# A change to a kernel

A Trainium2 kernel in Tile. Each change is traced through the code before it is run; then its result is given, and at the end why.

## The inputs

From the reference program:

~~~python
D_MODEL = 2048
BATCH = 1
SEQ = 256
DEPTH = 2
GRID_W = 64
N_MIXERS = 2
HEAD_DIM = 128
A_HEADS = 16
A_KV_HEADS = 4
ROPE_THETA = 10000.0
A_Q_BLOCK = 128
A_QKV_WIDTH = (A_HEADS + 2 * A_KV_HEADS) * HEAD_DIM
B_GROUPS = ((128, 1), (512, 4), (2048, 16))
B_HEADS_PER_GROUP = 8
B_Q_BLOCK = 64
B_WIDTH = len(B_GROUPS) * B_HEADS_PER_GROUP * HEAD_DIM
B_QKV_WIDTH = 3 * B_WIDTH
REL_BUCKETS = 32
REL_MAX_DISTANCE = 1024
D_FF = 5632
CONV_WIDTH = 3
EPS = 1e-6
NEG_INF = -1e30
N_A_LAYERS = (DEPTH + 1) // 2
N_B_LAYERS = DEPTH // 2
kernel_name = "hybrid_axial_gqa_dilated_convffn_encoder"
_drawn_inputs = setup_inputs
def setup_inputs(seed: int = 0) -> dict:
    key = jax.random.key(seed)
    ks = jax.random.split(key, 16)
    f32 = jnp.float32
    nrm = lambda k, shape, sc: jax.random.normal(k, shape, f32) * sc
    return {
        "x": jax.random.normal(ks[0], (BATCH, SEQ, D_MODEL), f32),
        "a_w_qkv": nrm(ks[1], (N_A_LAYERS, D_MODEL, A_QKV_WIDTH), D_MODEL ** -0.5),
        "a_w_o": nrm(ks[2], (N_A_LAYERS, A_HEADS * HEAD_DIM, D_MODEL), (A_HEADS * HEAD_DIM) ** -0.5),
        "a_q_gain": 1.0 + nrm(ks[3], (N_A_LAYERS, HEAD_DIM), 0.02),
        "a_k_gain": 1.0 + nrm(ks[4], (N_A_LAYERS, HEAD_DIM), 0.02),
        "b_w_qkv": nrm(ks[5], (N_B_LAYERS, D_MODEL, B_QKV_WIDTH), D_MODEL ** -0.5),
        "b_w_o": nrm(ks[6], (N_B_LAYERS, B_WIDTH, D_MODEL), B_WIDTH ** -0.5),
        "rel_bias": nrm(ks[7], (REL_BUCKETS, len(B_GROUPS) * B_HEADS_PER_GROUP), 0.5),
        "mix_norm": 1.0 + nrm(ks[8], (DEPTH, D_MODEL), 0.02),
        "ffn_norm": 1.0 + nrm(ks[9], (DEPTH, D_MODEL), 0.02),
        "w_up": nrm(ks[10], (DEPTH, D_MODEL, 2 * D_FF), D_MODEL ** -0.5),
        "conv_w": nrm(ks[11], (DEPTH, CONV_WIDTH, 2 * D_FF), CONV_WIDTH ** -0.5),
        "conv_b": nrm(ks[12], (DEPTH, 2 * D_FF), 0.01),
        "w_down": nrm(ks[13], (DEPTH, D_FF, D_MODEL), D_FF ** -0.5),
        "final_norm": 1.0 + nrm(ks[14], (D_MODEL,), 0.02),
    }
def setup_inputs(seed=0):
    import zlib
    import numpy as np
    out = dict(_drawn_inputs(seed))
    spreads = {}
    factors = {'a_q_gain': 8.0,
     'a_k_gain': 8.0,
     'mix_norm': 8.0,
     'conv_b': 5.507,
     'final_norm': 21.625,
     'ffn_norm': 4.929,
     'rel_bias': 3.565}
    for name, (base, spread) in spreads.items():
        noise = np.random.default_rng([zlib.crc32(name.encode()), seed]).standard_normal(out[name].shape)
        drawn = base * np.exp(spread * noise) if base else spread * noise
        out[name] = __import__('jax').numpy.asarray(drawn.astype(out[name].dtype))
    for name, factor in factors.items():
        out[name] = (out[name] * factor).astype(out[name].dtype)
    return out
~~~

## The kernel

This version passes the check below.

~~~python
from contextlib import ExitStack
import concourse.bass as bass
import concourse.tile as tile
from concourse import mybir
from concourse._compat import with_exitstack
F32 = mybir.dt.float32
F32R = mybir.dt.float32r
AF = mybir.ActivationFunctionType
ALU = mybir.AluOpType
AX = mybir.AxisListType
P = 128
D = 2048
NT = 256
NKT = D // P
EPS = 1e-6
NPAIR = 11
HALVES = ((0, 6), (6, 11))
SCALE = 128.0 ** -0.5
NRAW, NHL = 3, 3
AHEAD = 30
NWARM = 11
@with_exitstack
def tile_encoder(ctx: ExitStack, tc: tile.TileContext, x, xT, w_a, w_ao, q_gain, k_gain, w_b, w_bo,
                 rel_bias, gains, w_up, conv, w_down, final_norm, rope, ident_c, onehot, out):
    nc = tc.nc
    PS = bass.MemoryType.PSUM
    cpool = ctx.enter_context(tc.tile_pool(name="cpool", bufs=1))
    hpool = ctx.enter_context(tc.tile_pool(name="hpool", bufs=1))
    spool = ctx.enter_context(tc.tile_pool(name="spool", bufs=1))
    small = ctx.enter_context(tc.tile_pool(name="small", bufs=2))
    accp = ctx.enter_context(tc.tile_pool(name="accp", bufs=4, space=PS))
    psp = ctx.enter_context(tc.tile_pool(name="psp", bufs=4, space=PS))
    dpool = ctx.enter_context(tc.tile_pool(name="dpool", bufs=1, space=bass.MemoryType.DRAM))
    ident = cpool.tile([P, P], F32, name="ident")
    gain = cpool.tile([P, 4, NKT], F32, name="gain")
    nc.scalar.dma_start(gain, gains)
    nc.gpsimd.dma_start(ident, ident_c)
    h = hpool.tile([P, 2, D], F32, name="h")
    nhalf = cpool.tile([P, 8], F32, name="nhalf")
    nc.gpsimd.memset(nhalf, -0.5)
    uid = [0]
    def nm(s):
        uid[0] += 1
        return f"{s}_{uid[0]}"
    def ps_tile():
        return psp.tile([P, 512], F32, tag="ps", name=nm("ps"))
    turn = [0]
    def copy(o, i):
        turn[0] ^= 1
        if turn[0]:
            nc.scalar.activation(o, i, AF.Copy)
        else:
            nc.vector.tensor_copy(o, i)
    pending = []
    def start(gen):
        if next(gen, StopIteration) is not StopIteration:
            pending.append(gen)
    def step():
        while pending:
            if next(pending[0], StopIteration) is not StopIteration:
                return
            pending.pop(0)
    def drain():
        while pending:
            step()
    def feed(accs, lhs, wap, first, last, by_m=False, pieces=1):
        raw = spool.tile([P, 4, 512], F32, tag="raw", name=nm("raw"), bufs=NRAW)
        rawf, w = raw.rearrange("p a c -> p (a c)"), 2048 // pieces
        for i in range(pieces):
            nc.sync.dma_start(rawf[:, i * w:(i + 1) * w], wap[:, i * w:(i + 1) * w])
        def mms(order):
            for m, kt in order:
                (wh, wl), j = hls[kt // 2], kt % 2
                xh, xl = lhs[kt]
                st, sp = first and kt == 0, last and kt == 3
                c = slice(m * P, (m + 1) * P)
                nc.tensor.matmul(accs[m], xh[:, c], wh[:, j, :], start=st, stop=False)
                nc.tensor.matmul(accs[m], xh[:, c], wl[:, j, :], start=False, stop=False)
                nc.tensor.matmul(accs[m], xl[:, c], wh[:, j, :], start=False, stop=sp)
        hls = []
        for s in range(2):
            wh = spool.tile([P, 2, 512], F32R, tag="wh", name=nm("wh"), bufs=NHL)
            wl = spool.tile([P, 2, 512], F32R, tag="wl", name=nm("wl"), bufs=NHL)
            r = raw[:, 2 * s:2 * s + 2, :]
            with tc.high_priority(offset=AHEAD):
                nc.scalar.activation(wh, r, AF.Copy)
                nc.vector.tensor_tensor(wl, r, wh.bitcast(F32), ALU.subtract)
            hls.append((wh, wl))
            if not by_m:
                mms([(m, kt) for kt in (2 * s, 2 * s + 1) for m in range(2)])
                step()
        if by_m:
            mms([(m, kt) for m in range(2) for kt in range(4)])
    def new_acc():
        return [accp.tile([P, 512], F32, tag="acc", name=nm("acc")) for _ in range(2)]
    def project(w, n, lhs, kgs, by_m=False):
        accs = new_acc()
        for i, kg in enumerate(kgs):
            end = i == len(kgs) - 1
            feed(accs, [lhs[4 * kg + j] for j in range(4)], w[n, kg], i == 0, end, by_m and end)
        return accs
    def project2(w, n0, n1, lhs, kgs, late, first_done, hook=None):
        a0, a1 = new_acc(), new_acc()
        early = len(kgs) - late
        for k, part in enumerate((range(early), range(early, len(kgs)))):
            if k == 1:
                drain()
            for accs, n in ((a0, n0), (a1, n1)):
                for i in part:
                    kg = kgs[i]
                    if hook is not None:
                        hook(n == n0, kg)
                    feed(accs, [lhs[4 * kg + j] for j in range(4)], w[n, kg], i == 0, i == len(kgs) - 1,
                         pieces=2 if hook is not None and i == 0 and n == n0 else 1)
                if k == 1 and n == n0:
                    first_done(a0)
        return a1
    def split(hi, lo, src):
        if lo is None:
            copy(hi, src)
            return
        nc.scalar.activation(hi, src, AF.Copy)
        nc.vector.tensor_tensor(lo, src, hi.bitcast(F32), ALU.subtract)
    def split_scaled(hi, lo, src, sc):
        nc.scalar.activation(hi, src, AF.Copy, scale=sc)
        if lo is None:
            return
        nc.vector.scalar_tensor_tensor(lo, src, sc, hi.bitcast(F32), ALU.mult, ALU.subtract)
    def mm3(o, lhsT, rhs, ls, rs, start, stop):
        (lh, ll), (rh, rl) = lhsT, rhs
        if ll is None:
            nc.tensor.matmul(o, lh[ls], rh[rs], start=start, stop=stop)
            return
        nc.tensor.matmul(o, lh[ls], rh[rs], start=start, stop=False)
        nc.tensor.matmul(o, lh[ls], rl[rs], start=False, stop=False)
        nc.tensor.matmul(o, ll[ls], rh[rs], start=False, stop=stop)
    def pair_tile(pool, shape, tag, bufs=1, whole=False):
        if whole:
            return pool.tile(shape, F32, tag=tag + "h", name=nm(tag), bufs=bufs), None
        return tuple(pool.tile(shape, F32R, tag=tag + c, name=nm(tag + c), bufs=bufs) for c in "hl")
    def new_slot(kt):
        return (hpool.tile([P, NT], F32R, tag=f"ah{kt}", name=nm("ah")),
                hpool.tile([P, NT], F32R, tag=f"al{kt}", name=nm("al")))
    def new_slots(kts):
        return {kt: new_slot(kt) for kt in kts}
    def sumsq_cols(ss, n, junk):
        for m in range(2):
            nc.scalar.activation(junk(), h[:, m, n * 512:(n + 1) * 512], AF.Square,
                                 accum_out=ss[:, m, n:n + 1])
    def transpose_cols(hT, n, g):
        for kp in range(2):
            if kp:
                yield
            t = ps_tile()
            for j in range(2):
                kt = 4 * n + 2 * kp + j
                for m in range(2):
                    nc.tensor.transpose(t[:, j * NT + m * P:j * NT + (m + 1) * P],
                                        h[:, m, kt * P:(kt + 1) * P], ident)
            for j in range(2):
                kt = 4 * n + 2 * kp + j
                hi = hpool.tile([P, NT], F32R, tag=f"xh{kt}", name=nm("xh"))
                lo = hpool.tile([P, NT], F32R, tag=f"xl{kt}", name=nm("xl"))
                split_scaled(hi, lo, t[:, j * NT:(j + 1) * NT], gain[:, g, kt:kt + 1])
                hT[kt] = (hi, lo)
    def late_transpose(hT, n, g):
        for _ in range(2):
            yield
        yield from transpose_cols(hT, n, g)
    def rsqrt_mean(dst, ss, n):
        w = ss.shape[-1]
        ms = small.tile([P, w], F32, tag="ms", name=nm("ms"))
        nc.vector.tensor_scalar(ms, ss, 1.0 / n, EPS, op0=ALU.mult, op1=ALU.add)
        nc.gpsimd.tensor_tensor(dst, ms, nhalf[:, :w], ALU.pow)
    warm = spool.tile([P, 2, 512], F32R, tag="wl", name="warm", bufs=NHL)
    nc.vector.memset(warm[:, 0, :].bitcast(F32), 0.0)
    wps = ps_tile()
    for _ in range(NWARM):
        nc.tensor.matmul(wps, warm[:, 0, :P], warm[:, 0, :], start=True, stop=True)
    def finish_rstd(ss):
        tot = small.tile([P, 2], F32, tag="tot", name=nm("tot"))
        nc.vector.tensor_reduce(tot, ss, axis=AX.X, op=ALU.add)
        rstd = small.tile([P, 2], F32, tag="rstd", name=nm("rstd"))
        rsqrt_mean(rstd, tot, D)
        return rstd
    def add_residual(accs, n):
        for m in range(2):
            hs = h[:, m, n * 512:(n + 1) * 512]
            nc.vector.tensor_tensor(hs, accs[m], hs, ALU.add)
    def new_ss():
        return small.tile([P, 2, 4], F32, tag="ss", name=nm("ss"))
    def junk_of(pool):
        return lambda: pool.tile([P, 512], F32, tag="junk", name=nm("junk"))
    def ffn(l, hT, ss_in, g_next, last, side=None):
        with tc.tile_pool(name=nm("fpool"), bufs=1) as fp:
            junk = junk_of(fp)
            cw = fp.tile([P, 4, 2 * NPAIR * 4], F32, name=nm("cw"))
            nc.gpsimd.dma_start(cw, conv[l])
            rstd = finish_rstd(ss_in)
            part = small.tile([P, 2], F32, tag="part", name=nm("part"), bufs=1)
            hTn, ss = {}, new_ss()
            if last:
                fin = fp.tile([P, D], F32, name="fin")
                nc.gpsimd.dma_start(fin, final_norm.partition_broadcast(P))
            def up_post(accs, blk, cv, after=None):
                us = []
                for m in range(2):
                    u = fp.tile([P, 512], F32, tag="us", name=nm("us"), bufs=4)
                    nc.scalar.activation(u, accs[m], AF.Copy, scale=rstd[:, m:m + 1])
                    us.append(u)
                yield
                for cp in range(2):
                    yield
                    t = ps_tile()
                    for j in range(2):
                        c = 2 * cp + j
                        for m in range(2):
                            nc.tensor.transpose(t[:, j * NT + m * P:j * NT + (m + 1) * P],
                                                us[m][:, c * P:(c + 1) * P], ident)
                    for j in range(2):
                        c = 2 * cp + j
                        ct = blk * 4 + c
                        s = t[:, j * NT:(j + 1) * NT]
                        o = cv[:, c, :]
                        nc.scalar.activation(o, s, AF.Identity, bias=cw[:, 3, ct:ct + 1],
                                             scale=cw[:, 1, ct:ct + 1])
                        for d0, d1, s0, tap in ((P, NT, 0, 0), (1, P, P, 0), (0, P, P, 2), (P, NT - 1, 1, 2)):
                            nc.vector.scalar_tensor_tensor(o[:, d0:d1], s[:, s0:s0 + d1 - d0],
                                                           cw[:, tap, ct:ct + 1], o[:, d0:d1],
                                                           ALU.mult, ALU.add)
                if after is not None:
                    yield
                    after()
            def glu(cg, cv, slots, k0):
                nc.scalar.activation(cg, cg, AF.Silu)
                nc.vector.tensor_tensor(cg, cg, cv, ALU.mult)
                for c in range(4):
                    hi, lo = slots[k0 + c]
                    split(hi, lo, cg[:, c, :])
            kgs = list(range(4))
            for hf, (p0, p1) in enumerate(HALVES):
                slots = {}
                for p in range(p0, p1):
                    slots.update(new_slots(range(4 * (p - p0), 4 * (p - p0) + 4)))
                    cg, cv = (fp.tile([P, 4, NT], F32, tag=t, name=nm(t), bufs=2) for t in ("cg", "cv"))
                    def after(cg=cg, cv=cv, slots=slots, k0=4 * (p - p0)):
                        glu(cg, cv, slots, k0)
                    if p == 0:
                        va = project2(w_up[l], p, NPAIR + p, hT, kgs, 1,
                                      lambda a, p=p, cg=cg: start(up_post(a, p, cg)))
                    else:
                        start(up_post(project(w_up[l], p, hT, kgs), p, cg))
                        va = project(w_up[l], NPAIR + p, hT, kgs)
                    start(up_post(va, NPAIR + p, cv, after))
                    if p == 1 and side is not None:
                        side()
                def done(accs, n):
                    if hf == 1 and last:
                        for m in range(2):
                            cols = slice(n * 512, (n + 1) * 512)
                            hs = h[:, m, cols]
                            nc.vector.tensor_tensor(hs, accs[m], hs, ALU.add)
                            if n < 3:
                                nc.scalar.activation(junk(), hs, AF.Square, accum_out=ss[:, m, n:n + 1])
                                nc.gpsimd.tensor_tensor(hs, hs, fin[:, cols], ALU.mult)
                            else:
                                nc.vector.scalar_tensor_tensor(junk(), hs, 1.0, hs, ALU.mult, ALU.mult,
                                                               accum_out=ss[:, m, n:n + 1])
                                finish(m)
                        if n == 2:
                            nc.vector.tensor_reduce(part, ss[:, :, :3], axis=AX.X, op=ALU.add)
                            nc.vector.tensor_scalar(part, part, 1.0 / D, EPS, op0=ALU.mult, op1=ALU.add)
                        return
                    add_residual(accs, n)
                    if hf == 1:
                        sumsq_cols(ss, n, junk)
                        start(late_transpose(hTn, n, g_next))
                def finish(m):
                    ms = small.tile([P, 1], F32, tag="ms", name=nm("ms"))
                    nc.vector.tensor_scalar(ms, ss[:, m, 3:4], 1.0 / D, part[:, m:m + 1],
                                            op0=ALU.mult, op1=ALU.add)
                    r = small.tile([P, 1], F32, tag="rstd", name=nm("rstd"))
                    nc.gpsimd.tensor_tensor(r, ms, nhalf[:, :1], ALU.pow)
                    for n in (3, 0, 1, 2):
                        hs = h[:, m, n * 512:(n + 1) * 512]
                        if n == 3:
                            nc.vector.scalar_tensor_tensor(hs, hs, r, fin[:, n * 512:(n + 1) * 512],
                                                           ALU.mult, ALU.mult)
                        elif n == 0 or m == 0:
                            nc.scalar.activation(hs, hs, AF.Copy, scale=r)
                        else:
                            nc.vector.tensor_scalar(hs, hs, r, None, op0=ALU.mult)
                        eng = nc.scalar if m == 1 and n % 2 == 0 else nc.sync
                        eng.dma_start(out.rearrange("(p m) c -> m p c", m=2)[m, :, n * 512:(n + 1) * 512], hs)
                np_ = p1 - p0
                wd = w_down[l][:, p0:p1]
                done(project2(wd, 0, 1, slots, list(range(np_)), 1, lambda a: done(a, 0)), 1)
                for n in (2, 3):
                    done(project(wd, n, slots, list(range(np_)), last and hf == 1 and n == 3), n)
        return hTn, ss
    def out_proj(w, slots, kgs, late, g_next, junk):
        hTn, ss = {}, new_ss()
        def done(accs, n):
            add_residual(accs, n)
            sumsq_cols(ss, n, junk)
            start(late_transpose(hTn, n, g_next))
        done(project2(w, 0, 1, slots, kgs, late, lambda a: done(a, 0)), 1)
        for n in (2, 3):
            done(project(w, n, slots, kgs), n)
        return hTn, ss
    def evac_scaled(pool, accs, rstd, bufs=2):
        o = pool.tile([P, 2, 512], F32, tag="stg", name=nm("stg"), bufs=bufs)
        for m in range(2):
            nc.scalar.activation(o[:, m, :], accs[m], AF.Copy, scale=rstd[:, m:m + 1])
        return o
    def evac_split(pool, accs, rstd, whole=False):
        hi, lo = pair_tile(pool, [P, 2, 512], "v", 1, whole)
        for m in range(2):
            split_scaled(hi[:, m, :], lo if lo is None else lo[:, m, :], accs[m], rstd[:, m:m + 1])
        return hi, lo
    def heads_T(o, s):
        for hp in range(2):
            if hp:
                yield
            t = ps_tile()
            for j in range(2):
                for m in range(2):
                    i = 2 * hp + j
                    nc.tensor.transpose(t[:, j * NT + m * P:j * NT + (m + 1) * P],
                                        s[:, m, i * P:(i + 1) * P], ident)
            hi, lo = (v if v is None else v[:, 2 * hp:2 * hp + 2, :].rearrange("p a c -> p (a c)") for v in o)
            split(hi, lo, t)
    def mixer_a():
        with tc.tile_pool(name="apool", bufs=1) as ap:
            junk = junk_of(ap)
            hT, ss_in = {}, new_ss()
            kgs = list(range(4))
            rp = ap.tile([P, 2, 2, P], F32, name="rp")
            gbs = [ap.tile([P, P], F32, name=f"gb{i}") for i in range(2)]
            tabs = {}
            rstd = []
            def tables():
                nc.sync.dma_start(rp, rope)
                for (nme, g), gb in zip((("k", k_gain), ("q", q_gain)), gbs):
                    nc.sync.dma_start(gb, g.partition_broadcast(P))
                    ct = ap.tile([P, 2, P], F32, name="ct_" + nme)
                    st = ap.tile([P, 2, P], F32, name="st_" + nme)
                    gv = gb.rearrange("p (f e c) -> p f e c", f=2, e=2)
                    for m in range(2):
                        nc.gpsimd.tensor_tensor(ct[:, m, :], rp[:, 0, m, :], gb, ALU.mult)
                        so = st[:, m, :].rearrange("p (f e c) -> p f e c", f=2, e=2)
                        si = rp[:, 1, m, :].rearrange("p (f e c) -> p f e c", f=2, e=2)
                        for e in range(2):
                            nc.gpsimd.tensor_tensor(so[:, :, e, :], si[:, :, e, :], gv[:, :, 1 - e, :], ALU.mult)
                    tabs[nme] = (ct, st)
            def load_xT(n):
                xt = ap.tile([P, 4, NT], F32, tag=("qTh", "qTl", "vh", "vl")[n], name=nm("xt"))
                nc.sync.dma_start(xt, xT[:, 4 * n:4 * n + 4, :])
                for j in range(4):
                    kt = 4 * n + j
                    hT[kt] = (hpool.tile([P, NT], F32R, tag=f"xh{kt}", name=nm("xh")),
                              hpool.tile([P, NT], F32R, tag=f"xl{kt}", name=nm("xl")))
                    split_scaled(*hT[kt], xt[:, j, :], gain[:, 0, kt:kt + 1])
            def load_x(n):
                nc.sync.dma_start(h[:, :, n * 512:(n + 1) * 512],
                                  x[:, n * 512:(n + 1) * 512].rearrange("(p m) c -> p m c", m=2))
                sumsq_cols(ss_in, n, junk)
            def hook(first_block, kg):
                if first_block and kg < 3:
                    load_xT(kg)
                elif first_block:
                    load_x(2)
                    load_x(3)
                    rstd.append(finish_rstd(ss_in))
                elif kg == 0:
                    load_xT(3)
                elif kg == 1:
                    load_x(0)
                    tables()
                elif kg == 2:
                    load_x(1)
            def qk_post(accs, which):
                s = evac_scaled(ap, accs, rstd[0], 1)
                ct, st = tabs[which]
                ssq = small.tile([P, 8], F32, tag="ssq", name=nm("ssq"))
                r = small.tile([P, 8], F32, tag="rqk", name=nm("rqk"), bufs=3)
                ro = ap.tile([P, 2, 512], F32, tag="ro", name=nm("ro"))
                t2 = ap.tile([P, 2, 512], F32, tag="t2", name=nm("t2"))
                sq = ap.tile([P, 2, 512], F32, tag="sq", name=nm("sq"))
                for m in range(2):
                    nc.scalar.activation(sq[:, m, :], accs[m], AF.Square, scale=rstd[0][:, m:m + 1])
                rv, sv = (t.rearrange("p m (a c) -> p m a c", a=4) for t in (ro, s))
                nc.vector.tensor_tensor(rv, sv, ct[:, :, None, :].to_broadcast([P, 2, 4, P]), ALU.mult)
                for m in range(2):
                    t5, s5 = (t[:, m, :].rearrange("p (a f e c) -> p a f e c", a=4, f=2, e=2) for t in (t2, s))
                    st5 = st[:, m, :].rearrange("p (f e c) -> p f e c", f=2, e=2)
                    for e in range(2):
                        nc.gpsimd.tensor_tensor(t5[:, :, :, e, :], s5[:, :, :, 1 - e, :],
                                                st5[:, None, :, e, :].to_broadcast([P, 4, 2, 32]), ALU.mult)
                nc.vector.tensor_tensor(ro, ro, t2, ALU.add)
                nc.vector.tensor_reduce(ssq, sq.rearrange("p m (a c) -> p (m a) c", a=4), axis=AX.X, op=ALU.add)
                rsqrt_mean(r, ssq, P)
                return ro, r
            slots = new_slots(range(16))
            kT = pair_tile(ap, [P, 4, NT], "kT")
            def k_gen(accs):
                ro, rk = qk_post(accs, "k")
                for m in range(2):
                    kv = ro[:, m, :].rearrange("p (a c) -> p a c", a=4)
                    nc.vector.tensor_tensor(kv, kv, rk[:, 4 * m:4 * m + 4, None].to_broadcast([P, 4, P]),
                                            ALU.mult)
                yield
                yield
                yield from heads_T(kT, ro)
            va = project2(w_a, 4, 5, hT, kgs, 1, lambda a: start(k_gen(a)), hook)
            v = evac_split(ap, va, rstd[0])
            def attend(g, accs):
                ro, rq = qk_post(accs, "q")
                nc.vector.tensor_scalar(rq, rq, SCALE, None, op0=ALU.mult)
                rqv = rq.rearrange("p (m a) -> p m a", m=2)
                qT = pair_tile(ap, [P, 4, NT], "qT")
                yield
                yield
                yield
                for _ in heads_T(qT, ro):
                    pass
                prs, pTs, ots = {}, {}, {}
                for k in range(6):
                    yield
                    if k < 4:
                        i = k
                        s = ps_tile()
                        for m in range(2):
                            mm3(s[:, m * NT:(m + 1) * NT], qT, kT,
                                (slice(None), i, slice(m * P, (m + 1) * P)), (slice(None), g), True, True)
                        mx = small.tile([P, 2], F32, tag="mx", name=nm("mx"), bufs=3)
                        nc.vector.tensor_reduce(mx, s.rearrange("p (m c) -> p m c", m=2), axis=AX.X,
                                                op=ALU.max, negate=True)
                        nc.vector.tensor_tensor(mx, mx, rqv[:, :, i], ALU.mult)
                        pr = ap.tile([P, 2, NT], F32, tag="pr", name=nm("pr"), bufs=2)
                        l = small.tile([P, 2], F32, tag="l", name=nm("l"), bufs=3)
                        for m in range(2):
                            nc.scalar.activation(pr[:, m, :], s[:, m * NT:(m + 1) * NT], AF.Exp,
                                                 bias=mx[:, m:m + 1], scale=rq[:, 4 * m + i:4 * m + i + 1],
                                                 accum_out=l[:, m:m + 1])
                        nc.vector.reciprocal(l, l)
                        for m in range(2):
                            nc.vector.tensor_scalar(pr[:, m, :], pr[:, m, :], l[:, m:m + 1], None, op0=ALU.mult)
                        prs[i] = pr
                    if 1 <= k < 5:
                        i = k - 1
                        pr = prs.pop(i)
                        t = ps_tile()
                        for m in range(2):
                            for kt in range(2):
                                nc.tensor.transpose(t[:, kt * NT + m * P:kt * NT + (m + 1) * P],
                                                    pr[:, m, kt * P:(kt + 1) * P], ident)
                        pTs[i] = pair_tile(ap, [P, 2 * NT], "pT", 2)
                        split(pTs[i][0], pTs[i][1], t)
                    if k >= 2:
                        i = k - 2
                        pT = pTs.pop(i)
                        if i % 2 == 0:
                            ot = ps_tile()
                        j = i % 2
                        for kt in range(2):
                            mm3(ot[:, j * NT:(j + 1) * NT], v, pT,
                                (slice(None), kt, slice(g * P, (g + 1) * P)),
                                (slice(None), slice(kt * NT, (kt + 1) * NT)), kt == 0, kt == 1)
                        hi, lo = slots[4 * g + i]
                        split(hi, lo, ot[:, j * NT:(j + 1) * NT])
            for g in range(4):
                start(attend(g, project(w_a, g, hT, kgs)))
            return out_proj(w_ao, slots, kgs, 1, 1, junk)
    scr0 = dpool.tile([8, P, 512], F32, name="scr0")
    scr1 = dpool.tile([16, P, 256], F32, name="scr1")
    def bias_lines():
        with tc.tile_pool(name="lpool", bufs=1) as lp:
            oh = lp.tile([P, 1024], F32, name="oh")
            nc.gpsimd.dma_start(oh, onehot)
            rb = lp.tile([P, 24], F32, name="rb")
            nc.gpsimd.memset(rb, 0.0)
            nc.gpsimd.memset(rb[32:33, :], -1e30)
            nc.gpsimd.dma_start(rb[:32, :], rel_bias)
            lh = lp.tile([P, 24, 32], F32, name="lh")
            nc.vector.tensor_copy(lh, rb[:, :, None].to_broadcast([P, 24, 32]))
            for b in range(6):
                c0, w = ((0, 512), (512, 256), (768, 256))[b // 2]
                t = ps_tile()
                nc.tensor.matmul(t[:, :w], lh[:, 4 * b:4 * b + 4, :].rearrange("p a r -> p (a r)"),
                                 oh[:, c0:c0 + w], start=True, stop=True)
                ln = lp.tile([P, 512], F32, tag="ln", name=nm("ln"), bufs=2)
                nc.vector.tensor_copy(ln[:, :w], t[:, :w])
                dst = scr0[4 * b:4 * b + 4] if b < 2 else scr1[4 * (b - 2):4 * (b - 2) + 4]
                for i in range(4):
                    nc.gpsimd.dma_start(dst[:, 32 * i:32 * i + 32, :], ln[:, :w])
    def mixer_b(hT, ss_in):
        with tc.tile_pool(name="bpool", bufs=1) as bp:
            junk = junk_of(bp)
            rstd = finish_rstd(ss_in)
            slots = {}
            kgs = list(range(4))
            bt0 = bp.tile([P, 4, 2, NT], F32, name="bt0")
            btg = [bp.tile([P, 4, P], F32, name=f"btg{g}") for g in range(2)]
            def biases(hf, g):
                if g == 0:
                    for m in range(2):
                        for b in range(2):
                            rho, sig = divmod(255 + b - m, 2)
                            src = bass.AP(tensor=scr0.tensor,
                                          offset=scr0.offset + 4 * hf * P * 512 + sig * 256 + rho,
                                          ap=[[511, P], [P * 512, 4], [1, P]])
                            nc.gpsimd.dma_start(bt0[:, :, m, b * P:(b + 1) * P], src)
                    return [bt0[:, i] for i in range(4)]
                bt = btg[g - 1]
                src = bass.AP(tensor=scr1.tensor,
                              offset=scr1.offset + ((g - 1) * 8 + 4 * hf) * P * 256 + 127,
                              ap=[[255, P], [P * 256, 4], [1, P]])
                nc.gpsimd.dma_start(bt, src)
                return [bt[:, i] for i in range(4)]
            allp = slice(None)
            for hf in range(2):
                nmx = small.tile([P, 3, 8], F32, tag="nmx", name=nm("nmx"))
                lsum = small.tile([P, 3, 8], F32, tag="lsum", name=nm("lsum"))
                nmv = nmx.rearrange("p g (m a) -> p g m a", m=2)
                probs = []
                e = small.tile([P, 3, 8], F32, tag="e", name=nm("e"))
                def k_gen(accs, kT):
                    ks = evac_scaled(bp, accs, rstd)
                    yield
                    yield
                    yield from heads_T(kT, ks)
                def s_gen(g, accs, kT, bts, nmx=nmx, lsum=lsum, nmv=nmv, probs=probs, e=e):
                    qs = evac_scaled(bp, accs, rstd)
                    qT = pair_tile(bp, [P, 4, NT], "qT", 1, g > 0)
                    yield
                    yield
                    yield from heads_T(qT, qs)
                    W = NT if g == 0 else P
                    for i in range(4):
                        yield
                        s = ps_tile()
                        for m in range(2):
                            ks_ = (allp, i) if g == 0 else (allp, i, slice(m * P, (m + 1) * P))
                            mm3(s[:, m * W:(m + 1) * W], qT, kT, (allp, i, slice(m * P, (m + 1) * P)), ks_,
                                True, True)
                        lg = bp.tile([P, 2, NT], F32, tag="lg", name=nm("lg"), bufs=2)
                        lgv = lg[:, :, :W]
                        b = bts[i] if g == 0 else bts[i][:, None, :].to_broadcast([P, 2, P])
                        nc.vector.scalar_tensor_tensor(lgv, s[:, :2 * W].rearrange("p (m c) -> p m c", m=2),
                                                       SCALE, b, ALU.mult, ALU.add)
                        nc.vector.tensor_reduce(nmv[:, g, :, i], lgv, axis=AX.X, op=ALU.max, negate=True)
                        sl = (2 * g + 1) * 4 + i
                        if g == 0:
                            pr = [hpool.tile([P, NT], F32, tag=f"a{c}{sl}", name=nm("pr")) for c in "hl"]
                        else:
                            pt = hpool.tile([P, NT], F32, tag=f"ah{sl}", name=nm("pr"))
                            pr = [pt[:, :P], pt[:, P:]]
                        for m in range(2):
                            c = 4 * m + i
                            nc.scalar.activation(pr[m], lg[:, m, :W], AF.Exp, bias=nmx[:, g, c:c + 1],
                                                 accum_out=lsum[:, g, c:c + 1])
                        probs.append(pr)
                    if g < 2:
                        return
                    mn = small.tile([P, 8], F32, tag="mn", name=nm("mn"))
                    nc.vector.tensor_tensor(mn, nmx[:, 0, :], nmx[:, 1, :], ALU.min)
                    nc.vector.tensor_tensor(mn, mn, nmx[:, 2, :], ALU.min)
                    nc.vector.tensor_tensor(e, mn[:, None, :].to_broadcast([P, 3, 8]), nmx, ALU.subtract)
                    nc.scalar.activation(e, e, AF.Exp)
                    nc.vector.tensor_tensor(lsum, lsum, e, ALU.mult)
                    nc.vector.tensor_tensor(mn, lsum[:, 0, :], lsum[:, 1, :], ALU.add)
                    nc.vector.tensor_tensor(mn, mn, lsum[:, 2, :], ALU.add)
                    nc.vector.reciprocal(mn, mn)
                    nc.vector.tensor_tensor(e, e, mn[:, None, :].to_broadcast([P, 3, 8]), ALU.mult)
                def v_gen(g, accs, hf=hf, probs=probs, e=e):
                    v = evac_split(bp, accs, rstd, g > 0)
                    pTs = {}
                    yield
                    for k in range(5):
                        yield
                        if k < 4:
                            i = k
                            pr = probs[4 * g + i]
                            t = ps_tile()
                            for m in range(2):
                                c = 4 * m + i
                                nc.vector.tensor_scalar(pr[m], pr[m], e[:, g, c:c + 1], None, op0=ALU.mult)
                                for kt in range(2 if g == 0 else 1):
                                    nc.tensor.transpose(t[:, kt * NT + m * P:kt * NT + (m + 1) * P],
                                                        pr[m][:, kt * P:(kt + 1) * P], ident)
                            pT = pTs[i] = pair_tile(bp, [P, 2 * NT], "pT", 2, g > 0)
                            n = 2 * NT if g == 0 else NT
                            split(pT[0][:, :n], pT[1] if pT[1] is None else pT[1][:, :n], t[:, :n])
                        if k >= 1:
                            i = k - 1
                            j = i % 2
                            pT = pTs.pop(i)
                            if j == 0:
                                o = ps_tile()
                            for kt in range(2):
                                vs = (allp, kt, slice(i * P, (i + 1) * P))
                                if g == 0:
                                    mm3(o[:, j * NT:(j + 1) * NT], v, pT, vs,
                                        (allp, slice(kt * NT, (kt + 1) * NT)), kt == 0, kt == 1)
                                else:
                                    mm3(o[:, j * NT + kt * P:j * NT + (kt + 1) * P], v, pT, vs,
                                        (allp, slice(kt * P, (kt + 1) * P)), True, True)
                            sl = (2 * g + hf) * 4 + i
                            slots[sl] = new_slot(sl)
                            hi, lo = slots[sl]
                            split(hi, lo, o[:, j * NT:(j + 1) * NT])
                for g in range(3):
                    bts = biases(hf, g)
                    ka = project(w_b, 6 * g + 2 + hf, hT, kgs)
                    kT = pair_tile(bp, [P, 4, NT], "kT", 1, g > 0)
                    start(k_gen(ka, kT))
                    start(s_gen(g, project(w_b, 6 * g + hf, hT, kgs), kT, bts))
                for g in range(3):
                    start(v_gen(g, project(w_b, 6 * g + 4 + hf, hT, kgs)))
            return out_proj(w_bo, slots, [0, 2, 4, 1, 3, 5], 3, 3, junk)
    hT, ss = mixer_a()
    hT, ss = ffn(0, hT, ss, 2, False, bias_lines)
    hT, ss = mixer_b(hT, ss)
    ffn(1, hT, ss, None, True)
def _bucket(rel):
    import numpy as np
    nb, exact = 16, 8
    n = np.abs(rel)
    nf = np.maximum(n, 1).astype(np.float32)
    big = exact + (np.log(nf / np.float32(exact)) / np.float32(np.log(1024 / exact))
                   * np.float32(nb - exact)).astype(np.int32)
    big = np.minimum(big, nb - 1)
    return np.where(rel > 0, nb, 0) + np.where(n < exact, n, big)
def _constants():
    import numpy as np
    t = np.arange(NT)
    inv = (np.float32(10000.0) ** (-np.arange(32, dtype=np.float32) / np.float32(32))).astype(np.float32)
    rope = np.zeros((P, 2, 2, P), np.float32)
    for half, pos in ((0, t // 64), (1, t % 64)):
        ang = pos.astype(np.float32)[:, None] * inv[None, :]
        c, s = np.cos(ang), np.sin(ang)
        b = 64 * half
        for tab, q1, q2 in ((0, c, c), (1, -s, s)):
            rope[:, tab, :, b:b + 64] = np.concatenate([q1, q2], axis=1).reshape(P, 2, 64)
    oh = np.zeros((P, 1024), np.float32)
    pos = np.arange(512)
    rel = pos - 255
    row = np.where(np.abs(rel) <= 64, _bucket(rel), 32)
    oh[row, (pos % 2) * 256 + pos // 2] = 1.0
    pos = np.arange(255)
    rel = 2 * (pos - 127)
    for c, dil in ((512, 4), (768, 16)):
        oh[np.where(rel % dil == 0, _bucket(rel), 32), c + pos] = 1.0
    return rope, np.eye(P, dtype=np.float32), oh
def _pack(w):
    k, n = w.shape
    return w.reshape(k // 512, 4, P, n // 512, 512).transpose(3, 0, 2, 1, 4).reshape(n // 512, k // 512, P, 2048)
def kernel(**inputs):
    import numpy as np
    import concourse.bacc as _bacc
    import concourse.tile as _tile
    from concourse.bass_utils import run_bass_kernel_spmd as _run
    a = {k: np.asarray(v) for k, v in inputs.items()}
    rope, eye, oh = _constants()
    mn, fn = a["mix_norm"], a["ffn_norm"]
    gains = np.stack([mn[0], fn[0], mn[1], fn[1]]).reshape(4, NKT, P).transpose(2, 0, 1)
    conv = np.concatenate([a["conv_w"], a["conv_b"][:, None, :]], axis=1)
    conv = conv.reshape(2, 4, 88, P).transpose(0, 3, 1, 2)
    ins = [
        ("x", a["x"].reshape(NT, D)),
        ("xT", a["x"].reshape(P, 2, NKT, P).transpose(3, 2, 1, 0).reshape(P, NKT, NT)),
        ("w_a", _pack(a["a_w_qkv"][0])),
        ("w_ao", _pack(a["a_w_o"][0])),
        ("q_gain", a["a_q_gain"][0]),
        ("k_gain", a["a_k_gain"][0]),
        ("w_b", _pack(a["b_w_qkv"][0])),
        ("w_bo", _pack(a["b_w_o"][0])),
        ("rel_bias", a["rel_bias"]),
        ("gains", gains),
        ("w_up", np.stack([_pack(a["w_up"][l]) for l in range(2)])),
        ("conv", conv),
        ("w_down", np.stack([_pack(a["w_down"][l]) for l in range(2)])),
        ("final_norm", a["final_norm"]),
        ("rope", rope),
        ("ident", eye),
        ("onehot", oh),
    ]
    nc = _bacc.Bacc("TRN2", target_bir_lowering=False, num_devices=1)
    arrays, args = {}, []
    for name, v in ins:
        v = np.ascontiguousarray(v)
        arrays[f"in_{name}_dram"] = v
        args.append(nc.dram_tensor(f"in_{name}_dram", v.shape, mybir.dt.from_np(v.dtype), kind="ExternalInput").ap())
    args.append(nc.dram_tensor("out_0_dram", (NT, D), F32, kind="ExternalOutput").ap())
    with _tile.TileContext(nc) as tc:
        tile_encoder(tc, *args)
    r = _run(nc, [arrays], core_ids=[0])
    return r.results[0]["out_0_dram"].reshape(1, NT, D)
~~~

## The check

Each version is built for the chip and then run in the instruction-level simulator with its race detector on. The run must end, and the outputs must be finite and agree with the reference within bounds. A version can fail by a data race, a semaphore race, a deadlock, NaN or inf, wrong values, a read of memory that it has not written, or a refusal by the build. The simulator fills memory that was never written with NaN and refuses most reads of bytes that still belong to an earlier tile. Tile gives a tile its slot at its first write; tiles of one tag take their slots in the order in which the code first writes them, while other ready work may be reordered; a deadlock over slots is found when the kernel is built.

## Change 1, to the kernel above

~~~diff
--- before.py
+++ after.py
@@ -194,66 +194,85 @@
     def ffn(l, hT, ss_in, g_next, last, side=None):
         with tc.tile_pool(name=nm("fpool"), bufs=1) as fp:
             junk = junk_of(fp)
-            cw = fp.tile([P, 4, 2 * NPAIR * 4], F32, name=nm("cw"))
-            nc.gpsimd.dma_start(cw, conv[l])
+            shifted = fp.tile([P, 2, 512], F32, name=nm("shifted"))
+            nc.gpsimd.memset(shifted, 0.0)
             rstd = finish_rstd(ss_in)
             part = small.tile([P, 2], F32, tag="part", name=nm("part"), bufs=1)
             hTn, ss = {}, new_ss()
             if last:
                 fin = fp.tile([P, D], F32, name="fin")
                 nc.gpsimd.dma_start(fin, final_norm.partition_broadcast(P))
-            def up_post(accs, blk, cv, after=None):
-                us = []
+            blocks = [b for p in range(NPAIR) for b in (p, NPAIR + p)]
+            rows, taps = [], []
+            def load_row():
+                if blocks:
+                    rows.append(fp.tile([1, 4 * 512], F32, tag="row", name=nm("row")))
+                    nc.gpsimd.dma_start(rows[0], conv[l, blocks.pop(0)])
+            def load_taps():
+                if rows:
+                    taps.append(fp.tile([P, 4, 512], F32, tag="taps", name=nm("taps")))
+                    nc.gpsimd.partition_broadcast(taps[0].rearrange("p a c -> p (a c)"), rows.pop())
+                    load_row()
+            load_row()
+            load_taps()
+            def up_post(accs, cg=None, after=None):
+                u = fp.tile([P, 2, 512], F32, tag="u", name=nm("u"), bufs=2)
                 for m in range(2):
-                    u = fp.tile([P, 512], F32, tag="us", name=nm("us"), bufs=4)
-                    nc.scalar.activation(u, accs[m], AF.Copy, scale=rstd[:, m:m + 1])
-                    us.append(u)
+                    nc.scalar.activation(u[:, m, :], accs[m], AF.Copy, scale=rstd[:, m:m + 1])
+                nc.sync.dma_start(shifted[1:P, 0, :], u[0:P - 1, 1, :])
+                nc.sync.dma_start(shifted[0:P - 1, 1, :], u[1:P, 0, :])
+                yield
+                w = taps.pop()
+                cv = cg if cg is not None else fp.tile([P, 2, 512], F32, tag="cv", name=nm("cv"))
+                b = fp.tile([P, 2, 512], F32, tag="b", name=nm("b"))
+                c = fp.tile([P, 2, 512], F32, tag="c", name=nm("c"))
+                nc.gpsimd.tensor_tensor(b, u, w[:, 0:2, :], ALU.mult)
+                nc.gpsimd.tensor_tensor(b, b, w[:, 3:4, :].to_broadcast([P, 2, 512]), ALU.add)
+                nc.vector.tensor_tensor(cv, u, w[:, 2:3, :].to_broadcast([P, 2, 512]), ALU.mult)
+                yield
+                yield
+                nc.vector.tensor_tensor(c, shifted, w[:, 0:2, :], ALU.mult)
+                load_taps()
+                nc.vector.tensor_tensor(cv, cv, c, ALU.add)
+                yield
+                for m in range(2):
+                    nc.vector.tensor_tensor(cv[:, m, :], cv[:, m, :], b[:, 1 - m, :], ALU.add)
+                if cg is not None:
+                    nc.scalar.activation(cv, cv, AF.Silu)
+                if after is not None:
+                    yield from after(cv)
+            def glu(cg, cv, slots, k0):
+                yield
+                nc.vector.tensor_tensor(cg, cg, cv, ALU.mult)
                 yield
                 for cp in range(2):
                     yield
                     t = ps_tile()
                     for j in range(2):
-                        c = 2 * cp + j
                         for m in range(2):
+                            c = 2 * cp + j
                             nc.tensor.transpose(t[:, j * NT + m * P:j * NT + (m + 1) * P],
-                                                us[m][:, c * P:(c + 1) * P], ident)
+                                                cg[:, m, c * P:(c + 1) * P], ident)
                     for j in range(2):
-                        c = 2 * cp + j
-                        ct = blk * 4 + c
-                        s = t[:, j * NT:(j + 1) * NT]
-                        o = cv[:, c, :]
-                        nc.scalar.activation(o, s, AF.Identity, bias=cw[:, 3, ct:ct + 1],
-                                             scale=cw[:, 1, ct:ct + 1])
-                        for d0, d1, s0, tap in ((P, NT, 0, 0), (1, P, P, 0), (0, P, P, 2), (P, NT - 1, 1, 2)):
-                            nc.vector.scalar_tensor_tensor(o[:, d0:d1], s[:, s0:s0 + d1 - d0],
-                                                           cw[:, tap, ct:ct + 1], o[:, d0:d1],
-                                                           ALU.mult, ALU.add)
-                if after is not None:
-                    yield
-                    after()
-            def glu(cg, cv, slots, k0):
-                nc.scalar.activation(cg, cg, AF.Silu)
-                nc.vector.tensor_tensor(cg, cg, cv, ALU.mult)
-                for c in range(4):
-                    hi, lo = slots[k0 + c]
-                    split(hi, lo, cg[:, c, :])
+                        split(*slots[k0 + 2 * cp + j], t[:, j * NT:(j + 1) * NT])
             kgs = list(range(4))
             for hf, (p0, p1) in enumerate(HALVES):
                 slots = {}
                 for p in range(p0, p1):
                     slots.update(new_slots(range(4 * (p - p0), 4 * (p - p0) + 4)))
-                    cg, cv = (fp.tile([P, 4, NT], F32, tag=t, name=nm(t), bufs=2) for t in ("cg", "cv"))
-                    def after(cg=cg, cv=cv, slots=slots, k0=4 * (p - p0)):
-                        glu(cg, cv, slots, k0)
+                    cg = fp.tile([P, 2, 512], F32, tag="cg", name=nm("cg"), bufs=2)
+                    def after(cv, cg=cg, slots=slots, k0=4 * (p - p0)):
+                        return glu(cg, cv, slots, k0)
                     if p == 0:
                         va = project2(w_up[l], p, NPAIR + p, hT, kgs, 1,
-                                      lambda a, p=p, cg=cg: start(up_post(a, p, cg)))
+                                      lambda a, cg=cg: start(up_post(a, cg)))
                     else:
-                        start(up_post(project(w_up[l], p, hT, kgs), p, cg))
+                        ga = project(w_up[l], p, hT, kgs)
+                        start(up_post(ga, cg))
                         va = project(w_up[l], NPAIR + p, hT, kgs)
-                    start(up_post(va, NPAIR + p, cv, after))
+                    start(up_post(va, None, after))
                     if p == 1 and side is not None:
-                        side()
+                        start(side())
                 def done(accs, n):
                     if hf == 1 and last:
                         for m in range(2):
@@ -485,6 +504,8 @@
             lh = lp.tile([P, 24, 32], F32, name="lh")
             nc.vector.tensor_copy(lh, rb[:, :, None].to_broadcast([P, 24, 32]))
             for b in range(6):
+                for _ in range(4):
+                    yield
                 c0, w = ((0, 512), (512, 256), (768, 256))[b // 2]
                 t = ps_tile()
                 nc.tensor.matmul(t[:, :w], lh[:, 4 * b:4 * b + 4, :].rearrange("p a r -> p (a r)"),
@@ -666,7 +687,7 @@
     mn, fn = a["mix_norm"], a["ffn_norm"]
     gains = np.stack([mn[0], fn[0], mn[1], fn[1]]).reshape(4, NKT, P).transpose(2, 0, 1)
     conv = np.concatenate([a["conv_w"], a["conv_b"][:, None, :]], axis=1)
-    conv = conv.reshape(2, 4, 88, P).transpose(0, 3, 1, 2)
+    conv = conv[:, [0, 2, 1, 3]].reshape(2, 4, 2 * NPAIR, 512).transpose(0, 2, 1, 3).reshape(2, 2 * NPAIR, 1, 2048)
     ins = [
         ("x", a["x"].reshape(NT, D)),
         ("xT", a["x"].reshape(P, 2, NKT, P).transpose(3, 2, 1, 0).reshape(P, NKT, NT)),
~~~

### Trace

1. Hunks, in order.
- `ffn` head: `cw` goes. `shifted` [P,2,512] is one tile, memset once. `load_row` (tag `row`, one slot) and `load_taps` (tag `taps`, one slot) arrive.
- `up_post`: tag `u` has two slots; `cv`, `b` and `c` have one each. Two SBUF-to-SBUF DMAs write `shifted`. The convolution is now token-major.
- `glu` becomes a generator that transposes after the product.
- Pair loop: `cg` is [P,2,512] with two slots; `start(side())` replaces `side()`.
- `bias_lines` gains four yields per block, six blocks.
- Host: `conv` is reordered to taps 0, 2, 1, bias, one row of 2048 per block.

2. Arithmetic of the convolution. Rows are laid out `(p m)`, so the token is 2p+m. For m=0 the previous token is (p-1,1), which `shifted[1:P, 0, :]` holds and w[0]=tap 0 multiplies. For m=1 the next is (p+1,0), held by `shifted[0:P-1, 1, :]` with w[1]=tap 2. The term `b[:, 1 - m, :]` supplies u0·tap0 to m=1 and u1·tap2 to m=0, plus the bias once. The edge rows keep the memset zero. The formula is right, provided `shifted` holds the same block as `u`.

3. Host shape: (2,4,22,512) transposed to (2,22,4,512), then (2,22,1,2048). `conv[l, block]` is [1,2048], matching the row tile. `blocks` runs 0, 11, 1, 12 and so on, the order of the generators. `taps.pop()` precedes the next `load_taps()`, so index 0 is always the new tile. Consistent.

4. Space in ffn 0, which is tight, in bytes per partition.
- hpool: 16384 + 48·1024 + 32·1024 = 98304. spool: 24576 + 12288 + 12288 = 49152.
- cpool: 512 + 256 + 32 = 800. small: ms, tot, rstd, ss, ssq, mn 64 each (384), part 32, rqk, mx, l 96 each (288), nmx, lsum, e 192 each (576): 1280.
- fpool: shifted 4096, row 8192, taps 8192, u 8192, cv 4096, b 4096, c 4096, cg 8192, junk 2048 = 51200.
- lpool: 4096 + 96 + 3072 + 4096 = 11360.
- Total 212096, against about 208 KiB (about 212,800). It fits by about 700. No refusal follows from the sum.

5. Operands. The GpSimd operations touch only SBUF. `accs` and `t` in PSUM are read by ScalarE and VectorE. The `glu` transposes read SBUF `cg`. Nothing is illegal there.

6. Does each generator read `shifted` before the next one overwrites it? `start` runs a generator to its first yield, so `u` and both DMAs are traced at once. `step` advances only `pending[0]`, and goes on to the next when one ends. For `up_post`: s1 takes the taps, writes `b` and the first `cv`; s2 does nothing; s3 does `nc.vector.tensor_tensor(c, shifted, ...)` and `load_taps()`; s4 adds `b`. A gate block ends at s4; an up block ends at s8 (glu: s5 product, s6 empty, s7 and s8 transposes). One `project` gives 4 feeds × 2 = 8 steps.

7. First trip, p=0. `project2` has late=1: after `first_done` starts gate 0, up 0 has one feed left, hence two steps. Gate 0 is at s2. Then `start(up_post(va, None, after))` traces the DMAs of up 0 into `shifted`, before gate 0 traces its `c`. Gate 0 therefore multiplies up 0's neighbours: finite and wrong for 512 channels, in both layers. Tracked dependencies preserve this wrong order faithfully, so no race arises.

8. Next, p=1. Project gate 1: step 1 is gate 0's s3; step 2 its s4 and up 0's s1; steps 3 to 8 bring up 0 to s7. Gate 1 starts, after up 0's read of `shifted`. Project up 1: step 1 ends up 0 and does gate 1's s1; gate 1 ends by step 4. Up 1 starts, then `start(side())` queues `bias_lines` at the first of its 24 yields. This trip is in order.

9. Middle trips, with the bias generator in the queue. Project gate 2: 8 steps finish up 1 and resume bias once. Gate 2 starts, behind bias. Project up 2: resumes 2 to 9. Up 2 starts. Project gate 3: resumes 10 to 17. Gate 3 starts. Project up 3: resumes 18 to 24 in seven steps; the 24th ends bias and performs gate 2's s1; the eighth step is gate 2's s2. Then up 3 starts. At that point the queue is gate 2, up 2, gate 3, up 3, with no `c` of gate 2 traced.

10. Can four live `u` tiles pass through two slots? Call them u(g2), u(u2), u(g3), u(u3).
- u(g3) needs u(g2) released. Its readers are its DMAs and gate 2's s1, none of which depends on u(g3), so later ready work frees it.
- u(u3) needs u(u2) released (u(g3) is read later still). A reader of u(u2) is up 2's `nc.gpsimd.tensor_tensor(b, u, w[:, 0:2, :], ALU.mult)`.
- That needs the one `taps` slot, held by gate 2 until its `c` has read `w`, and the one `b` slot, held until gate 2's final adds.
- Gate 2's `c` reads `shifted`, whose last traced writers are up 3's DMAs from u(u3).
The ring closes: u(u3) → u(u2)'s release → up 2's taps and `b` → gate 2's `c` → DMA from u(u3). Reordering cannot break it, since every edge is a data dependency or a slot.

11. Remaining places. `bias_lines` closes lpool by the end of that queue run, and `drain()` precedes the down projection's late part, so lpool leaves before fpool. `accs` are evacuated in each first segment, so the accumulator slots add no separate fault. ffn 1 has no `side`, so only step 7 applies there.

12. Weighing. Step 7 gives wrong values on every schedule, but only if a program is produced. Step 10 is a slot cycle in ffn 0, present on every schedule and found while building, so it comes first. The forecast is a deadlock over `u`, `taps`, `b` and the single `shifted`; the smaller doubt is the step count, which has a margin of one.

Verdict before the run: it deadlocks (chance of passing: 3 in 100).

### Result

The version deadlocked.

~~~text
DeadlockException: Deadlock detected!
Tile taps_808_3897 (needed by I-3898, InstPartitionBroadcast from kernel.py::214) is waiting for a slot of tag 'taps' of pool 'fpool_518' (bufs=1); all of that tag's slots are held by taps_685_3260.
Tile row_809_3899 (needed by I-3900, InstDMACopy from kernel.py::210) is waiting for a slot of tag 'row' of pool 'fpool_518' (bufs=1); all of that tag's slots are held by row_686_3262.
Tile u_793_3862 (needed by I-3863, InstActivation from kernel.py::221) is waiting for a slot of tag 'u' of pool 'fpool_518' (bufs=2); all of that tag's slots are held by u_728_3529, u_764_3697.
Tile acc_834_4052 (needed by I-4060, InstMatmult from kernel.py::77) is waiting for a slot of tag 'acc' of pool 'accp' (bufs=4); all of that tag's slots are held by acc_765_3702, acc_766_3703, acc_803_3876, acc_804_3877.
Tile wh_849_4126 (needed by I-4128, InstActivation from kernel.py::86) is waiting for a slot of tag 'wh' of pool 'spool' (bufs=3); all of that tag's slots are held by wh_837_4056, wh_842_4086, wh_845_4104.
Tile raw_878_4244 (needed by I-4245, InstDMACopy from kernel.py::70) is waiting for a slot of tag 'raw' of pool 'spool' (bufs=3); all of that tag's slots are held by raw_844_4102, raw_854_4151, raw_861_4191.
If the tiles on a line above must be live at the same time, raise bufs= for their tag or give some of them another tag.
  line 717, in kernel: with _tile.TileContext(nc) as tc:
~~~

## Trying a fix

Step 10 found this ring: waiting `u_793` is up 3's; holders `u_728` and `u_764` are up 2's and gate 3's. `taps_685`, gate 2's, blocks `taps_808`. Step 7's wrong values share the root. A repair can write `shifted` within the generator's queued turn; a second buffer exceeds the about 700 bytes left.

~~~diff
--- before.py
+++ after.py
@@ -220,7 +220,7 @@
                 for m in range(2):
                     nc.scalar.activation(u[:, m, :], accs[m], AF.Copy, scale=rstd[:, m:m + 1])
+                yield
                 nc.sync.dma_start(shifted[1:P, 0, :], u[0:P - 1, 1, :])
                 nc.sync.dma_start(shifted[0:P - 1, 1, :], u[1:P, 0, :])
-                yield
                 w = taps.pop()
                 cv = cg if cg is not None else fp.tile([P, 2, 512], F32, tag="cv", name=nm("cv"))
~~~

Both DMAs now belong to s1, and only `pending[0]` gets past its first segment, so s3 reads its own block's neighbours. Gate 2's `c` no longer needs `u_793`; `u_728` is freed after gate 2 ends. Space and step counts are unchanged, and pairs 0 to 4 still finish before the down projection reads them. What remains is a fault hidden behind the build, such as in the broadcast of the tap row; a pass is likely. Chance of passing: 87 in 100.

The patched version passed the check.

The pass confirms that the build now orders every instruction and that the outputs agree with the reference within the check's bounds. It does not test the ring link by link, and the patched version was not run on a chip. The patch cures the fault. It gives up the early issue of the two DMAs in `start`, ahead of the block's queued turn.

## Why change 1 failed

The rule, read from the code: `shifted` is one tile, and a read of it waits for every write to the bytes it reads that was traced before it. Writes traced in `start` can therefore come ahead of an earlier block's read that is traced only at a later resume.

Before the change no neighbour buffer was shared: each segment transposed `us` into a fresh `t` and read the neighbours from that tile. `side()` also ran at once and put nothing ahead in `pending`.

On a chip. The build stops while the instructions are being ordered, so no program exists and nothing reaches a chip.

The trace in hindsight. Step 10 decided it, on the step count of step 9. Recounting the names confirms the order: a project makes 22, and the six extra before `u_793` are two bias blocks of two names plus gate 2's `b` and `c`. `taps_808` comes after the first `wh` and `wl` of the project holding `acc_803`, exactly the one step later that step 12's margin implies.

Step 4's 212096 bytes adds up. The `acc` line in the message is a consequence, as step 11 allowed.

Step 7's second fault, gate 0 multiplying up 0's neighbours, was not run in the failing version because the build stopped. The patched version does not have it: up 0's DMAs are traced only after gate 0's generator ends.

To carry over. Where queued generators write and read one shared tile, check which writes are traced at `start` and which reads only at a later resume. Then count how many generators can be started before the first one's read, especially when another generator is put ahead of them in the queue.
